# A change to a kernel

A Trainium2 kernel in raw Bass. Each change is traced through the code before it is run; then its result is given, and at the end why.

## The inputs

From the reference program:

~~~python
D_MODEL = 1024
BATCH = 1
SEQ = 512
DEPTH = 1
HEAD_DIM = 64
NSA_HEADS = 8
NSA_KV_HEADS = 2
SWA_HEADS = 8
SWA_KV_HEADS = 2
N_HEADS = NSA_HEADS + SWA_HEADS
MIX_WIDTH = N_HEADS * HEAD_DIM
CMP_LEN = 32
CMP_STRIDE = 16
CMP_HIDDEN = 128
SEL_LEN = 64
N_SEL = 16
NSA_WINDOW = 512
NSA_Q_BLOCK = 64
SWA_WINDOW = 128
SWA_Q_BLOCK = 128
D_FF = 2816
CONV_W = 3
PLE_DIM = 256
RMS_EPS = 1e-6
NEG_INF = -1e30
FORCE_BONUS = 1e6
NSA_Q_W = NSA_HEADS * HEAD_DIM
NSA_KV_W = NSA_KV_HEADS * HEAD_DIM
NSA_GATE_W = 3 * NSA_HEADS
SWA_Q_W = SWA_HEADS * HEAD_DIM
SWA_KV_W = SWA_KV_HEADS * HEAD_DIM
IN_SPLITS = [NSA_Q_W] + [NSA_KV_W] * 6 + [NSA_GATE_W, SWA_Q_W, SWA_KV_W, SWA_KV_W]
IN_WIDTH = sum(IN_SPLITS)
IN_SPLIT_POINTS = [int(v) for v in np.cumsum(IN_SPLITS)[:-1]]
DEPTH_2 = 2
CTX_LEN = 256
GRID_W = 64
N_MIXERS = 2
N_LAYERS_A = (DEPTH_2 + 1) // 2
N_LAYERS_B = DEPTH_2 // 2
BRANCH_WIDTH = D_MODEL
DA_HEAD_DIM = 64
DA_HEADS = BRANCH_WIDTH // (2 * DA_HEAD_DIM)
def setup_inputs(seed=0):
    out = dict(first_inputs(seed))
    for name, value in second_inputs(seed + 1).items():
        if name != "x":
            out[name + "_2"] = value
    return out
def setup_inputs(seed=0):
    import zlib
    import numpy as np
    out = dict(_drawn_inputs(seed))
    spreads = {}
    factors = {'cmp_pe_k': 8.0,
     'cmp_pe_v': 5.615,
     'attn_post_g': 3.562,
     'mlp_pre_g': 3.393,
     'conv_b': 8.0,
     'mlp_post_g': 5.152,
     'ada_b_2': 4.837,
     'pre_g_2': 3.731,
     'post_g_2': 4.706,
     'a_lambda_2': 3.996,
     'a_subln_g_2': 6.148,
     'b_qk_g_2': 8.0}
    for name, (base, spread) in spreads.items():
        noise = np.random.default_rng([zlib.crc32(name.encode()), seed]).standard_normal(out[name].shape)
        drawn = base * np.exp(spread * noise) if base else spread * noise
        out[name] = __import__('jax').numpy.asarray(drawn.astype(out[name].dtype))
    for name, factor in factors.items():
        out[name] = (out[name] * factor).astype(out[name].dtype)
    return out
~~~

## The kernel

This version passes the check below. Parts that the changes do not touch are left out, as marked.

~~~python
import math
import numpy as np
import concourse.bass as bass
from concourse import mybir
F32 = mybir.dt.float32
F32R = mybir.dt.float32r
I32 = mybir.dt.int32
ALU = mybir.AluOpType
ACT = mybir.ActivationFunctionType
AX = mybir.AxisListType
P = 128
S = 512
C = 256
D = 1024
KD = D // P
TX, TC = S // P, C // P
TA = TX + TC
T6 = TA * P
HD = 64
GD = 128
# ... lines 21 to 23 left out
PE_IN = 256
KP = PE_IN // P
# ... lines 26 to 29 left out
EPS = 1e-6
BIG = 1e30
LAM_INIT = 0.8 - 0.6 * math.exp(-0.3 * 0)
# ... lines 33 to 35 left out
Q_SCALES = [-(HD ** -0.5) / SLOPES[8 + i] for i in range(8)] + [-(HD ** -0.5) / SLOPES[i] for i in range(8)]
# ... lines 37 to 46 stand in the diff
        self.h, self.name, self.n, self.known, self.seen = nc.alloc_semaphore(name), name, 0, known, {}
    def up(self, event=None, by=1):
        self.n += by
        if event is not None:
            self.seen[event] = self.n
        return self.h, by
    def at(self, event):
        if self.known is None:
            return self.h, 1
        return self.h, self.known[self.name][event]
    def now(self):
        assert self.n > 0, self.name
        return self.h, self.n
# ... lines 60 to 82 left out
        self.nc, self.offset = nc, offset
    def tile(self, name, shape, dtype=F32):
        t = self.nc.alloc_sbuf_tensor_at(name, shape, dtype, offset=self.offset)
        self.offset += -(-4 * math.prod(shape[1:]) // 32) * 32
        return t
class Kernel:
    def __init__(self, nc, ins, outs, known):
        self.nc, self.ins, self.outs = nc, ins, outs
        self.sig = {n: Signal(nc, n, known) for n in SIGNALS}
        self.x_dram = nc.dram_tensor("x_scratch", [P, TX, D], F32).ap()
        self.gate_dram = nc.dram_tensor("gate_scratch", [3, D], F32).ap()
# ... lines 94 to 103 left out
    def lay_memory(self):
        nc = self.nc
        self.ps = nc.alloc_psum_tensor("ps", [P, 8, 512], F32)
# ... lines 107 to 109 left out
        self.ident, self.newton, self.small = m.tile("ident", [P, P]), m.tile("newton", [P, 8]), m.tile("small", [P, 8])
        self.ones, self.gsub = self.small[:, 0:1], self.small[:, 1:3]
        self.gx, self.cvec = m.tile("gx", [P, 4, KD]), m.tile("cvec", [P, 2, KD])
        self.halves, self.stat = m.tile("halves", [P, 2, 20]), m.tile("stat", [P, 2, 20])
        self.squares_y = m.tile("squares_y", [P, TX, 2])
        self.csil, self.adab = m.tile("csil", [P, 2, KD]), m.tile("adab", [P, 2, 3 * KD])
        self.postg, self.mod = m.tile("post_gains", [P, 2, KD]), m.tile("mod", [P, 4, 3 * KD])
# ... lines 117 to 120 left out
        self.acc, self.piece = m.tile("mod_acc", [P, 2, 512]), m.tile("mod_piece", [P, 3, 512])
# ... lines 122 to 163 left out
        self.y4 = m.tile("y4", [P, TX, D])
        self.post4 = m.tile("post4", [P, D])
        assert m.offset <= base + 32768
        m = Memory(nc, after_h)
        self.h6 = m.tile("h6_hi", [P, KD, T6], F32R), m.tile("h6_lo", [P, KD, T6], F32R)
        after_h6 = m.offset
        self.prow, self.pcol = m.tile("p_rows", [P, TX, PE_IN]), m.tile("p_cols", [P, KP, S])
# ... lines 171 to 176 stand in the diff
        self.v6, self.z6 = m.tile("v6", [P, 2, TA, P]), m.tile("z6", [P, T6])
        self.rot, self.rot2 = m.tile("rot6", [P, 4, 2, HD]), m.tile("rot6b", [P, 4, HD])
        assert m.offset <= after_h
# ... lines 180 to 188 left out
        m = Memory(nc, base + 8 * D)
        self.junkk, self.ssk = m.tile("junk_k", [P, GD]), m.tile("ssk", [P, 2, 12])
        m = Memory(nc, after_h - 32768)
        self.first_kv8 = m.tile("w_kv8_hi", [P, KD, 512], F32R), m.tile("w_kv8_lo", [P, KD, 512], F32R)
# ... lines 193 to 198 stand in the diff
        self.x7, self.post7 = m.tile("x7", [P, TA, D]), m.tile("post7", [P, 2, D])
        late = Memory(nc, m.offset)
        self.y7, self.tmp7 = m.tile("y7", [P, 2, D]), m.tile("tmp7", [P, 2, 512])
# ... lines 202 to 214 left out
    def x4(self, t):
        return self.x4a[:, t, :] if t < TX - 1 else self.x4b[:, :]
# ... lines 217 to 221 left out
        ins, w = self.ins, []
# ... lines 223 to 227 left out
        for nh in range(2):
# ... lines 229 to 232 left out
        for nh in range(2):
# ... lines 234 to 237 left out
        for nh in range(2):
            w.append((("gate", nh), [(0, 512, ins["w_ple_gate"][:, nh * 512:(nh + 1) * 512])], 0, KD))
        for hd in range(8):
            w.append((("head", hd), [(P * j, P, a_in[:, hd * P + j * D:hd * P + j * D + P]) for j in range(4)], 0, KD))
        for nh in range(2):
# ... lines 243 to 248 left out
        for nh in range(2):
# ... lines 250 to 263 left out
    def accs(self, layer, j):
        return self.acc1[:, j, :, :] if (layer, j) < (0, EARLY_MOD) else self.acc
    def xin(self):
        return self.ins["x"].rearrange("(t p) d -> p t d", p=P)
    def ctx_in(self):
# ... lines 269 to 274 stand in the diff
    def chunks(self, b, row4=4):
# ... lines 276 to 324 left out
def pool_program(k, pool):
# ... lines 326 to 330 left out
        pool.tensor_scalar(k.rows1[:, t, :], k.rows1[:, t, :], k.stat[:, 1, t:t + 1], None, ALU.mult).then_inc(*s["scaled"].up(("x1", t)))
    pair = 0
    for i, (tile, pieces, row0, chunks) in enumerate(k.weights):
# ... lines 334 to 336 left out
        for q in range(0, chunks, 2):
# ... lines 338 to 341 left out
            if q == 0:
                if tile == ("ff", 0):
                    pool.wait_ge(*s["o_lo"].at(6 * TX - 1))
                elif tile == ("kv8",):
                    pool.wait_ge(*s["y_lo"].at(7))
                elif k.before_in_slot[tile] is not None:
# ... lines 348 to 353 stand in the diff
                    pool.wait_ge(*s["roped8"].at(("kv8", TX + 1)))
            pool.tensor_scalar(hi, raw, 1.0, 0.0, ALU.mult, ALU.add).then_inc(*s["pool_step"].up())
            pool.wait_ge(*s["pool_step"].now())
            pool.tensor_tensor(lo, raw, hi, ALU.subtract).then_inc(*s["w_split"].up(pair))
# ... lines 358 to 367 left out
def pe_cols(k, pe, cols, tile, chunks, bank, c0, event, n=S):
# ... lines 369 to 373 left out
def pe_rows(k, pe, cols, tile, chunks, t, bank, c0, n, event, out0=0, start=True, stop=True, k0=0):
    for c in range(chunks):
        if c % 2 == 0:
            pe.wait_ge(*split_at(k, tile, c))
        a = [x[:, k0 + c, t * P:(t + 1) * P] for x in cols]
        m = three(pe, k.ps[:, bank, out0:out0 + n], a, k.hl(tile, c, c0, n), start and c == 0, stop and c == chunks - 1)
    m.then_inc(*k.sig["prod"].up(event))
def pe_turn(k, pe, row, bank, g, event):
    for j in range(4):
        c = (4 * g + j) * P
        m = pe.transpose(k.ps[:, bank, j * P:(j + 1) * P], row[:, c:c + P], k.ident[:, :])
    m.then_inc(*k.sig["turn_ps"].up(event))
# ... lines 386 to 415 left out
    return next(q for q in qs if slot in q.slots)
# ... lines 417 to 428 left out
    for hd in range(8):
        units += beside_units(hd)
    return units
def head_bank(k, unit):
    kind, hd, t = unit
    return EARLY[t] if kind == "row" and hd == 0 and t in EARLY else 5 + k.bank_order.index(unit) % 2
def head_read(unit):
    kind, hd, t = unit
# ... lines 437 to 628 left out
def pe_mod_sum(k, pe, layer, j, bank, c0=0):
# ... lines 630 to 632 left out
    for stream in range(2):
# ... lines 634 to 640 left out
    for stream in range(2):
# ... lines 642 to 650 left out
    def turn_out(t):
        pe.wait_ge(*s["scaled"].at(("out1", t)))
        if t == 0:
            pe.wait_ge(*s["o_lo"].at(6 * TX - 1))
        for g in range(2):
            if t > 0:
                pe.wait_ge(*s["turn_lo"].at(("h2", t - 1, g)))
            pe_turn(k, pe, k.rows1[:, t, :], 6 + g, g, ("h2", t, g))
# ... lines 659 to 664 left out
        for nh in range(2):
# ... lines 666 to 685 left out
def pe_gate_up(k, pe):
# ... lines 687 to 691 left out
    for j in range(1, N_FT):
        for i in range(4):
# ... lines 694 to 698 left out
            if i == 3 and j % 2 == 0:
                pe_mod_sum(k, pe, *GATE_UP_MOD[j // 2 - 1], bank)
                pe.wait_ge(*s["mod"].at(GATE_UP_MOD[j // 2 - 1]))
            pe_cols(k, pe, k.h1, ("ff", j), KD, bank, (i % 2) * FT + (i // 2) * P, ("ff", j, i))
def pe_down(k, pe):
    s = k.sig
    pe.wait_ge(*s["ff_lo"].at((N_FT - 1, 1)))
    pe_mod_end(k, pe, 0, 4)
    for nh in range(2):
        k0 = 0
        for i, c in enumerate(DOWN_PARTS):
# ... lines 710 to 794 stand in the diff
    m.then_inc(*s["head_turned"].up((hd, t)))
# ... lines 796 to 799 left out
        bank, i = head_bank(k, unit), k.bank_order.index(unit)
# ... lines 801 to 805 left out
        tile = ("head", h)
# ... lines 807 to 843 left out
def pe_head_at(k, pe, hd, i, j):
    s = k.sig
    if j == 0:
        pe.wait_ge(*s["head_mixed"].at((hd, i)))
# ... lines 848 to 854 stand in the diff
    m.then_inc(*s["head_at_ps"].up((hd, i, j)))
    k.at_before = (hd, i, j)
def pe_head_values(k, pe, hd, pair):
# ... lines 858 to 864 left out
        m = pe.matmul(out, k.v6[:, hd % 2, c, :], k.at6[:, c, :], start=c == chunks[0], stop=c == TA - 1)
# ... lines 866 to 886 stand in the diff
        for n in range(12):
# ... lines 888 to 901 left out
        for _ in beside:
# ... lines 903 to 907 left out
def pe_out0(k, pe):
    s = k.sig
    def turn_out(t):
        pe.wait_ge(*s["scaled"].at(("out3", t)))
        for g in range(2):
            if t > 0:
                pe.wait_ge(*s["turn_tmp"].at(("h8", t - 1, g)))
            pe_turn(k, pe, k.rows6[:, t % 2, :], 6 + g, g, ("h8", t, g))
# ... lines 916 to 919 left out
        for nh in range(2):
# ... lines 921 to 944 left out
    s, bank = k.sig, bank8(unit)
# ... lines 946 to 1028 left out
        half = len(chunks) // 2
# ... lines 1030 to 1046 left out
    for nh in range(2):
# ... lines 1048 to 1056 left out
        for nh in range(2):
# ... lines 1058 to 1061 left out
        for nh in range(2):
            part(t, nh, range(KD))
def act_turn(k, act, hi, bank, event, gain=None):
    s = k.sig
    act.wait_ge(*s["turn_ps"].at(event))
    if gain is None:
        act.activation(hi, k.chunks(bank), ACT.Copy, scale=1.0).then_inc(*s["turn_hi"].up(event))
        return
    for j in range(4):
        m = act.activation(hi[:, j, :], k.ps[:, bank, j * P:(j + 1) * P], ACT.Copy, scale=gain[:, j:j + 1])
    m.then_inc(*s["turn_hi"].up(event))
# ... lines 1073 to 1083 left out
def act_squares(k, act, x, junk, i, event):
    act.activation(junk[:, :], x, ACT.Square, accum_out=k.halves[:, 0, i:i + 1]).then_inc(*k.sig["sq"].up(event))
def act_scale(k, act, out, x, i, event):
    act.activation(out, x, ACT.Copy, scale=k.stat[:, 1, i:i + 1]).then_inc(*k.sig["scaled"].up(event))
# ... lines 1088 to 1098 left out
    s, ins = k.sig, k.ins
# ... lines 1100 to 1134 left out
    for _ in early[0]:
# ... lines 1136 to 1147 left out
    for _ in range(2):
# ... lines 1149 to 1155 left out
    for _ in early[1]:
# ... lines 1157 to 1203 left out
        before = quad_of(qs, slot - SLOTS_P)
# ... lines 1205 to 1274 left out
    def turn_out(t):
        for g in range(2):
            act_turn(k, act, k.h1[0][:, 4 * g:4 * g + 4, t * P:(t + 1) * P], 6 + g, ("h2", t, g), gain=k.gx[:, 1, 4 * g:4 * g + 4])
# ... lines 1278 to 1289 left out
    before = rows is not None and t > 0
# ... lines 1291 to 1306 left out
def act_gate_up(k, act):
# ... lines 1308 to 1313 left out
    mod = None
    for j in range(N_FT):
        if j % 2 == 0 and j < N_FT - 1:
            mod = act_mod_loads(k, act, *GATE_UP_MOD[j // 2], 2)
        for e in range(2):
# ... lines 1319 to 1327 left out
            act.activation(a_ps, a_ps, ACT.Tanh, scale=GELU_C).then_inc(*s["ff_th"].up((j, e)))
            act.wait_ge(*s["ff_gated"].at((j, e)))
            act.copy(k.g[0][:, f, :], u_ps).then_inc(*s["ff_hi"].up((j, e)))
            for _ in range(0 if j == N_FT - 1 else ((1, 3), (3, 2))[j % 2][e]):
                next(mod)
def act_mod_end(k, act, layer):
    s = k.sig
    for stream in range(2):
        n = 2 * layer + stream
# ... lines 1337 to 1343 stand in the diff
    act.wait_ge(*s["prod"].at(("ff", N_FT - 1, 3)))
    act.dma_start(k.post4[:, :], k.row(k.ins["mlp_post_g"])).then_inc(*s["post4_in"].up("all", 16))
    for t in range(TX - 1):
        act.dma_start(k.x4(t), k.x_dram[:, t, :]).then_inc(*s[f"x4_in{t}"].up("x", 16))
# ... lines 1348 to 1428 stand in the diff
        act.wait_ge(*s["head_valued"].at((hd - 2, 2)))
    act.copy(k.v6[:, hd % 2, t, :], k.ps[:, bank, 256:384]).then_inc(*s["head_v"].up((hd, t)))
def act_head_turned(k, act, hd, t):
    s, b, cols = k.sig, hd % 2, slice(t * P, (t + 1) * P)
    turned = k.ps[:, 7, :].rearrange("p (v n) -> p v n", v=4)
    act.wait_ge(*s["head_turned"].at((hd, t)))
    act.activation(k.q6[0:HD, b, :, cols], turned[0:HD, 0:2, :], ACT.Copy, scale=-(HD ** -0.5))
    act.activation(k.k6[:, b, :, cols], turned[:, 2:4, :], ACT.Copy, scale=1.0).then_inc(*s["head_hi"].up((hd, t)))
# ... lines 1437 to 1440 left out
        bank = head_bank(k, unit)
# ... lines 1442 to 1462 left out
    act.activation(x, k.outs6(), ACT.Ln, scale=1.0 / P, bias=k.lamt[:, 4:5]).then_inc(*s["head_ln"].up(hd))
    act.wait_ge(*s["head_ln"].at(hd))
    act.activation(x, x, ACT.Exp, scale=-0.5).then_inc(*s["head_rstd"].up(hd))
# ... lines 1466 to 1486 left out
def act_head_at(k, act, hd, i, j):
# ... lines 1488 to 1493 left out
    act.copy(k.at6[:, chunks[0]:chunks[-1] + 1, (t % 2) * P:(t % 2 + 1) * P],
# ... lines 1495 to 1512 stand in the diff
            for _ in range(n):
                next(beside, None)
# ... lines 1515 to 1538 left out
        for _ in beside:
# ... lines 1540 to 1556 left out
    def turn_out(t):
        gain, shift = k.modulated(1, t)
        for g in range(2):
            ks = slice(4 * g, 4 * g + 4)
            act_turn_shifted(k, act, k.h6[0][:, ks, t * P:(t + 1) * P], k.tmp7[:, g, :], 6 + g, ("h8", t, g),
                             ("h8", t - 1, g) if t > 0 else None, gain[:, ks], shift[:, ks])
# ... lines 1563 to 1585 left out
    s, bank = k.sig, bank8(("kv8", t))
# ... lines 1587 to 1602 left out
    s, bank = k.sig, bank8(unit)
    act.wait_ge(*s["prod"].at(unit))
    if unit[0] == "row8":
        _, pair, t = unit
# ... lines 1607 to 1699 left out
def dve_rsqrt(k, dve, out, ssq, count, event):
    for _ in dve_rsqrt_steps(k, dve, out, ssq, count, event):
        pass
def dve_inverse_rms(k, dve, i0, i1, event):
    dve_rsqrt(k, dve, k.stat[:, 1, i0:i1], k.halves[:, 0, i0:i1], D, event)
def dve_turn(k, dve, hi, lo, bank, event, gain=None):
    s = k.sig
    dve.wait_ge(*s["turn_hi"].at(event))
    if gain is None:
        dve.tensor_tensor(lo, k.chunks(bank), hi, ALU.subtract).then_inc(*s["turn_lo"].up(event))
        return
    for j in range(4):
        m = dve.scalar_tensor_tensor(lo[:, j, :], k.ps[:, bank, j * P:(j + 1) * P], gain[:, j:j + 1], hi[:, j, :], ALU.mult, ALU.subtract)
    m.then_inc(*s["turn_lo"].up(event))
def dve_turn_shifted(k, dve, hi, lo, tmp, event):
    s = k.sig
    dve.wait_ge(*s["turn_hi"].at(event))
    dve.tensor_tensor(lo, tmp.rearrange("p (k n) -> p k n", k=4), hi, ALU.subtract).then_inc(*s["turn_lo"].up(event))
# ... lines 1718 to 1743 left out
    for _ in dve_mod_steps(k, dve, 0, 0, 3):
# ... lines 1745 to 1770 left out
    for _ in dve_mod_steps(k, dve, 0, 1, 3):
# ... lines 1772 to 1825 left out
    gate = k.gates[:, :, g * 12:(g + 1) * 12].rearrange("p t (e b) -> p t e b", b=3)[:, :, :, 0]
# ... lines 1827 to 1885 left out
def dve_mod_steps(k, dve, layer, j, slots):
    s = k.sig
    yield
    for c in range(KD):
# ... lines 1890 to 1899 left out
        for stream in range(2):
            acc, w, piece = k.accs(layer, j)[:, stream, :], k.csil[:, stream, c:c + 1], k.pieces(layer, j)[:, i, :]
# ... lines 1902 to 1909 left out
def dve_mod_sum(k, dve, layer, j, bank, c0=0):
    s = k.sig
    dve.wait_ge(*s["acc_ps"].at((layer, j)))
    dve.tensor_tensor(k.mod[:, 2 * layer:2 * layer + 2, j * 4:j * 4 + 4], k.ps[:, bank, c0:c0 + 8].rearrange("p (s c) -> p s c", s=2),
                      k.adab[:, layer:layer + 1, j * 4:j * 4 + 4].to_broadcast([P, 2, 4]), ALU.add).then_inc(*s["mod"].up((layer, j)))
def dve_mod_end(k, dve, layer, bank):
    s = k.sig
    for stream in range(2):
        n = 2 * layer + stream
        m = k.mod[:, n, :]
        dve.wait_ge(*s["mod"].at((layer, 5)))
        dve.scalar_tensor_tensor(m[:, KD:2 * KD], m[:, KD:2 * KD], 1.0, k.gx[:, 2 + layer, :], ALU.add, ALU.mult)
        dve.tensor_tensor(m[:, 2 * KD:3 * KD], m[:, 2 * KD:3 * KD], k.postg[:, layer, :], ALU.mult).then_inc(*s["mod_end"].up(n))
# ... lines 1923 to 1929 stand in the diff
    dve_inverse_rms(k, dve, 2 * t, 2 * t + (2 if before else 1), (tag, t))
    dve.wait_ge(*s["rms"].at((tag, t)))
    for name, event in loads:
# ... lines 1933 to 1936 left out
    m.then_inc(*s["dve_step"].up())
# ... lines 1938 to 1942 left out
def dve_project_out(k, dve):
    s = k.sig
    def turn_out(t):
        for g in range(2):
            ks = slice(4 * g, 4 * g + 4)
            dve_turn(k, dve, *(x[:, ks, t * P:(t + 1) * P] for x in k.h1), 6 + g, ("h2", t, g), gain=k.gx[:, 1, ks])
# ... lines 1949 to 1955 left out
def dve_gate_up(k, dve):
    s = k.sig
    dve.wait_ge(*s["conv_in"].at("all"))
    mod = None
    for j in range(N_FT):
        if j % 2 == 0 and j < N_FT - 1:
            mod = dve_mod_steps(k, dve, *GATE_UP_MOD[j // 2], 2)
        if j % 2 == 0 and j > 0:
            dve_mod_sum(k, dve, *GATE_UP_MOD[j // 2 - 1], ff_bank(j, 3))
        for e in range(2):
# ... lines 1966 to 1968 left out
            dve.scalar_tensor_tensor(ce[:, 1:S], a_ps[:, 0:S - 1], k.conv[:, 1, f:f + 1], ce[:, 1:S], ALU.mult, ALU.add).then_inc(*s["dve_step"].up())
# ... lines 1970 to 1979 left out
            dve.tensor_tensor(k.g[1][:, f, :], u_ps, k.g[0][:, f, :], ALU.subtract).then_inc(*s["ff_lo"].up((j, e)))
            for _ in range(0 if j == N_FT - 1 else ((1, 3), (3, 2))[j % 2][e]):
                next(mod)
def dve_down(k, dve):
    s = k.sig
    dve_mod_end(k, dve, 0, 4)
    for b in DOWN_MOD.values():
# ... lines 1987 to 2044 stand in the diff
    shape = [P, n, half]
    a = sin.rearrange("p (o n) -> p o n", o=1)
    if s["dve_step"].n > 0:
        dve.wait_ge(*s["dve_step"].now())
# ... lines 2049 to 2051 left out
    dve.tensor_tensor(t2[:, :, half:2 * half], x[:, :, 0:half], a[:, :, half:2 * half].to_broadcast(shape), ALU.mult).then_inc(*s["dve_step"].up())
    dve.wait_ge(*s["dve_step"].now())
    if len(out.shape) == 3:
        return dve.tensor_tensor(out, t1, t2, ALU.add)
    dve.tensor_tensor(out[:, :, 1, :], t1, t2, ALU.add).then_inc(*s["dve_step"].up())
    dve.wait_ge(*s["dve_step"].now())
    return dve.tensor_tensor(out[:, :, 0, :], t1, t2, ALU.add)
def dve_head_rows(k, dve, hd, t):
    s = k.sig
# ... lines 2061 to 2069 stand in the diff
    turned = k.ps[:, 7, :].rearrange("p (v n) -> p v n", v=4)
    dve.wait_ge(*s["head_hi"].at((hd, t)))
    dve.scalar_tensor_tensor(k.q6[HD:P, b, :, cols], turned[HD:P, 0:2, :], -(HD ** -0.5), k.q6[0:HD, b, :, cols], ALU.mult, ALU.subtract)
    dve.tensor_tensor(k.k6lo[:, b, :, cols], turned[:, 2:4, :], k.k6[:, b, :, cols], ALU.subtract).then_inc(*s["head_ready"].up((hd, t)))
# ... lines 2074 to 2077 left out
        bank = head_bank(k, unit)
# ... lines 2079 to 2114 left out
def dve_head_y(k, dve, hd):
# ... lines 2116 to 2118 left out
    out = k.y6[:, hd, :] if hd < 7 else k.z6[:, :]
# ... lines 2120 to 2140 stand in the diff
            for _ in range(n):
                next(beside, None)
# ... lines 2143 to 2157 left out
        for _ in beside:
# ... lines 2159 to 2164 left out
def dve_out0(k, dve):
    s = k.sig
    def turn_out(t):
        for g in range(2):
            ks = slice(4 * g, 4 * g + 4)
            dve_turn_shifted(k, dve, *(x[:, ks, t * P:(t + 1) * P] for x in k.h6), k.tmp7[:, g, :], ("h8", t, g))
# ... lines 2171 to 2206 left out
    s, step, bank = k.sig, k.sig["dve_step"], bank8(unit)
# ... lines 2208 to 2212 left out
    _, pair, t = unit
    half = GD // 2
# ... lines 2215 to 2232 left out
    dve.tensor_reduce(f[:, 0:1], bank_view(k, [0, 1], P, 384), AX.XY, ALU.max).then_inc(*s["dve_step"].up())
# ... lines 2234 to 2256 left out
    half = GD // 2
# ... lines 2258 to 2278 left out
    for _ in dve_roots8(k, dve, 0):
# ... lines 2280 to 2316 left out
    for name, hd in (("a", HD), ("b", GD)):
# ... lines 2318 to 2348 left out
    ins = {n: nc.dram_tensor("in_" + n, a.shape, mybir.dt.from_np(a.dtype), kind="ExternalInput").ap()
           for n, a in arrays.items()}
    outs = {"out": nc.dram_tensor("out_0", (S, D), F32, kind="ExternalOutput").ap()}
# ... lines 2352 to 2358 left out
    for _ in range(2):
# ... lines 2360 to 2363 left out
~~~

## The check

Each version is built for the chip and then run in the instruction-level simulator with its race detector on. The run must end, and the outputs must be finite and agree with the reference within bounds. A version can fail by a data race, a semaphore race, a deadlock, NaN or inf, wrong values, a read of memory that it has not written, or a refusal by the build. The simulator fills memory that was never written with NaN and refuses most reads of bytes that still belong to an earlier tile.

## Change 1, to the kernel above

~~~diff
--- before.py
+++ after.py
@@ -37,10 +37,12 @@
 SLOTS_P = 8
 EARLY_MOD = 2
 GATE_UP_MOD = ((0, 2), (0, 3), (0, 4), (0, 5), (1, 0))
-DOWN_MOD = {6: (1, 1), 12: (1, 2), 18: (1, 3), 24: (1, 4), 30: (1, 5)}
+DOWN_MOD = {8: (1, 1), 14: (1, 2), 22: (1, 3), 28: (1, 4)}
+GATE_MOD = (1, 5)
+GATE_MOD_CHUNKS = (1, 1, 1, 2, 2, 1, 0, 0)
 CMP_AT = 3 * CMP_W
 CMP_PAD = 7 * CMP_W
-DOWN_PARTS = (8, 6, 4, 4)
+DOWN_PARTS = (4, 4, 6, 8)
 Y0 = TA + 2
 class Signal:
     def __init__(self, nc, name, known):
@@ -171,6 +173,9 @@
         self.wple, self.th = m.tile("w_ple", [P, KP, D]), m.tile("gate_tanh", [P, 2, 512])
         self.ctx5, self.junk5 = m.tile("ctx5", [P, TC, D]), m.tile("junk5", [P, D])
         self.x4b, self.tmp5 = m.tile("x4b", [P, D]), m.tile("tmp5", [P, 2, 512])
+        self.lam_in, self.lam_junk = m.tile("lam_in", [P, 4 * HD]), m.tile("lam_junk", [P, 2, HD])
+        self.end_col = m.tile("end_col", [P, P])
+        after_gate = m.offset
         m = Memory(nc, base)
         self.rows6 = Memory(nc, base).tile("rows6", [P, 2, D])
         self.y6, self.p6 = m.tile("y6", [P, 7, T6]), m.tile("p6", [P, 3, T6])
@@ -193,6 +198,7 @@
         m = Memory(nc, after_h6)
         self.q6, self.k6 = m.tile("q6", [P, 2, 2, T6], F32R), m.tile("k6_hi", [P, 2, 2, T6], F32R)
         self.k6lo, self.at6 = m.tile("k6_lo", [P, 2, 2, T6], F32R), m.tile("p6_turned", [P, TA, 256])
+        assert m.offset >= after_gate
         self.cosa, self.sina, self.lamt = m.tile("cos_a", [P, TX, HD // 2]), m.tile("sin_a", [P, TX, HD]), m.tile("lam", [P, 8])
         self.st6 = m.tile("st6", [P, 4, 8])
         m = Memory(nc, after_h6)
@@ -269,6 +275,8 @@
         return self.ins["ctx_2"].rearrange("(t p) d -> p t d", p=P)
     def row(self, v):
         return v.rearrange("(a n) -> a n", a=1).partition_broadcast(P)
+    def end_place(self, n):
+        return self.acc[0:KD, n, 0:P] if n < 2 else self.end_col[0:KD, :]
     def modulated(self, layer, t):
         m = self.mod[:, 2 * layer + (t >= TX), :]
         return m[:, KD:2 * KD], m[:, 0:KD]
@@ -348,6 +356,10 @@
                     pool.wait_ge(*s["prod"].at(product_behind(k.before_in_slot[tile])))
                 if tile == ("ff", 1):
                     pool.wait_ge(*s["rms"].at(("y1", "x", TX - 1)))
+                if tile == ("gate", 1):
+                    pool.wait_ge(*s["y_added"].at(TX - 1))
+                if tile == ("head", 1):
+                    pool.wait_ge(*s["rms"].at(("x4", TX - 1)))
                 if tile == ("q8", 0):
                     pool.wait_ge(*s["rms"].at(("y3", "x", TA - 1)))
                 if tile == ("z8", 0):
@@ -710,85 +722,105 @@
             for t in range(TX):
                 if nh == 1 and i == 0:
                     pe.wait_ge(*s["y_half"].at((0, t)))
+                if nh == 1 and i == 3 and t == TX - 1:
+                    pe.wait_ge(*s["mod"].at((1, 4)))
+                    pe_gate_turn_in(k, pe, 0)
                 pe_rows(k, pe, k.g, ("down", nh, i), c, t, t, 0, 512, ("down", nh, i, t), start=k0 == 0, stop=k0 + c == KF, k0=k0)
                 b = DOWN_MOD.get((4 * nh + i) * TX + t)
                 if b is not None:
                     pe.wait_ge(*(s["mod"].at((1, b[1] - 1)) if b != (1, 1) else s["end_copied"].at(1)))
                     pe_mod_sum(k, pe, *b, 4)
             k0 += c
+GATE_UNITS = [(t, nh) for nh in range(2) for t in range(TX)]
+def gate_before(u, back=2):
+    return GATE_UNITS[u - back] if u >= back else None
+def pe_gate_turn_in(k, pe, t):
+    s = k.sig
+    pe.wait_ge(*s["y_added"].at(t))
+    for g in range(2):
+        if t > 0:
+            pe.wait_ge(*s["turn_lo"].at(("in2", t - 1, g)))
+        pe_turn(k, pe, k.x4(t), 4 + g, g, ("in2", t, g))
+def out_turn_bank(t, g):
+    return 6 if g == 0 else 7 if t >= TX else 5
+def pe_gate_turn_out(k, pe, t):
+    s = k.sig
+    row = k.y4[:, t, :] if t < TX else k.ctx5[:, t - TX, :]
+    pe.wait_ge(*s["scaled"].at(("h6", t)))
+    for g in range(2):
+        if t == TX:
+            pe.wait_ge(*s["pcol"].at(g))
+        elif t == 0 and g == 1:
+            pe.wait_ge(*s["turn_lo"].at(("in2", TX - 1, 1)))
+        else:
+            pe.wait_ge(*s["turn_tmp"].at(("h6", {TX + 1: TX, 0: TX + 1}.get(t, t - 1), g)))
+        pe_turn(k, pe, row, out_turn_bank(t, g), g, ("h6", t, g))
 def pe_gate(k, pe):
     s = k.sig
-    def turn_in(t):
-        pe.wait_ge(*s["y_added"].at(t))
-        for g in range(2):
-            if t == 0:
-                pe.wait_ge(*s["mod"].at((1, 5)))
+    for u, (t, nh) in enumerate(GATE_UNITS):
+        if u + 1 < TX:
+            pe_gate_turn_in(k, pe, u + 1)
+        pe.wait_ge(*s["turn_lo"].at(("in2", t, 1)))
+        before = gate_before(u)
+        pe.wait_ge(*(s["gate_th"].at(before) if before is not None else s["y_half"].at((1, u))))
+        pe_rows(k, pe, k.h6, ("gate", nh), KD, t, u % 2, 0, 512, ("gate", t, nh))
+        if u == 0:
+            pe.wait_ge(*s["p_in"].at("all"))
+            for c in range(KP):
+                for j in range(TX):
+                    m = pe.transpose(k.ps[:, 6 + c, j * P:(j + 1) * P], k.prow[:, j, c * P:(c + 1) * P], k.ident[:, :])
+                m.then_inc(*s["p_ps"].up(c))
+            pe.wait_ge(*s["pcol"].at(1))
+        pe.wait_ge(*(s["gate_x"].at(before) if before is not None else s["y_half"].at((1, 2 + u))))
+        for c in range(KP):
+            m = pe.matmul(k.ps[:, 2 + u % 2, :], k.pcol[:, c, t * P:(t + 1) * P], k.wple[:, c, nh * 512:(nh + 1) * 512],
+                          start=c == 0, stop=c == KP - 1)
+        m.then_inc(*s["ple_ps"].up((t, nh)))
+        if u in (2, 3):
+            pe_gate_turn_out(k, pe, TX + u - 2)
+        if u >= 5:
+            pe_gate_turn_out(k, pe, u - 5)
+        if u == 6:
+            pe.wait_ge(*s["turn_lo"].at(("in2", TX - 1, 0)))
+            pe_mod_sum(k, pe, *GATE_MOD, 4)
+        if u == 7:
+            pe_mod_end(k, pe, 1, 4)
+EARLY = {TX: 4, TX + 1: 0, 0: 2, 1: 1, 2: 3}
+FIRST_ORDER = (TX, TX + 1, 0, 1, 2, 3)
+def tile_before(hd, t):
+    if hd == 0:
+        i = FIRST_ORDER.index(t)
+        return (0, FIRST_ORDER[i - 1]) if i > 0 else None
+    return (hd, t - 1) if t > 0 else (hd - 1, FIRST_ORDER[-1] if hd == 1 else TA - 1)
+def last_tile(hd):
+    return FIRST_ORDER[-1] if hd == 0 else TA - 1
+def pe_heads_first(k, pe):
+    s = k.sig
+    def row(t):
+        pe.wait_ge(*s["turn_lo"].at(("h6", t, 1)))
+        if t in EARLY:
+            bank = EARLY[t]
+            if bank == 4:
+                pe.wait_ge(*s["end_copied"].at(2))
             else:
-                pe.wait_ge(*s["turn_lo"].at(("in2", t - 1, g)))
-            pe_turn(k, pe, k.x4(t), 4 + g, g, ("in2", t, g))
-    def turn_p():
-        pe.wait_ge(*s["p_in"].at("all"))
-        for c in range(KP):
-            for t in range(TX):
-                m = pe.transpose(k.ps[:, 6 + c, t * P:(t + 1) * P], k.prow[:, t, c * P:(c + 1) * P], k.ident[:, :])
-            m.then_inc(*s["p_ps"].up(c))
-        pe.wait_ge(*s["pcol"].at(0))
-        pe_mod_end(k, pe, 1, 6)
-    outs = []
-    def turn_out(t):
-        row = k.y4[:, t, :] if t < TX else k.ctx5[:, t - TX, :]
-        pe.wait_ge(*s["scaled"].at(("h6", t)))
-        for g in range(2):
-            if not outs:
-                pe.wait_ge(*(s["end_copied"].at(2) if g == 0 else s["pcol"].at(1)))
-            else:
-                pe.wait_ge(*s["turn_tmp"].at(("h6", outs[-1], g)))
-            pe_turn(k, pe, row, 6 + g, g, ("h6", t, g))
-        outs.append(t)
-    pe.wait_ge(*s["y_half"].at((1, TX - 1)))
-    turn_in(0)
-    for t in range(TX):
-        if t + 1 < TX:
-            if t + 1 == 1:
-                pe.wait_ge(*s["y_added"].at(1))
-                turn_p()
-            turn_in(t + 1)
-        pe.wait_ge(*s["turn_lo"].at(("in2", t, 1)))
-        for nh in range(2):
-            if t > 0:
-                pe.wait_ge(*s["gate_th"].at((t - 1, nh)))
-            pe_rows(k, pe, k.h6, ("gate", nh), KD, t, nh, 0, 512, ("gate", t, nh))
-            pe.wait_ge(*s["pcol"].at(1))
-            if t > 0:
-                pe.wait_ge(*s["gate_x"].at((t - 1, nh)))
-            for c in range(KP):
-                m = pe.matmul(k.ps[:, 2 + nh, :], k.pcol[:, c, t * P:(t + 1) * P], k.wple[:, c, nh * 512:(nh + 1) * 512],
-                              start=c == 0, stop=c == KP - 1)
-            m.then_inc(*s["ple_ps"].up((t, nh)))
-            if t >= 2 and nh == 1:
-                turn_out(TX + t - 2)
-            if t >= 2 and nh == 0:
-                turn_out(t - 2)
-    turn_out(TX - 2)
-    pe_heads_ahead(k, pe)
-    turn_out(TX - 1)
-def pe_heads_ahead(k, pe):
-    s = k.sig
-    for t, b in ((0, 0), (1, 1), (2, 2), (TX, 3), (TX + 1, 4)):
-        pe.wait_ge(*s["turn_lo"].at(("h6", t, 1)))
-        if b < 2:
-            pe.wait_ge(*s["gate_th"].at((TX - 1, b)))
-        elif b < 4:
-            pe.wait_ge(*s["gate_x"].at((TX - 1, b - 2)))
+                pe.wait_ge(*s["gate_th" if bank < 2 else "gate_x"].at((TX - 2 + bank % 2, 1)))
         else:
-            pe.wait_ge(*s["turn_lo"].at(("in2", TX - 1, 0)))
-        pe_rows(k, pe, k.h6, ("head", 0), KD, t, b, 0, 384, ("row", 0, t))
-EARLY = {0: 0, 1: 1, 2: 2, TX: 3, TX + 1: 4}
+            bank = head_bank(k, ("row", 0, t))
+        pe_rows(k, pe, k.h6, ("head", 0), KD, t, bank, 0, 384, ("row", 0, t))
+    row(TX)
+    row(TX + 1)
+    pe_gate_turn_out(k, pe, TX - 1)
+    pe.wait_ge(*s["turn_tmp"].at(("h6", TX + 1, 1)))
+    for i, t in enumerate(FIRST_ORDER[2:]):
+        pe_head_turn(k, pe, 0, FIRST_ORDER[i])
+        row(t)
+    for t in FIRST_ORDER[4:]:
+        pe_head_turn(k, pe, 0, t)
 def pe_head_turn(k, pe, hd, t):
     s = k.sig
     pe.wait_ge(*s["head_roped" if t < TX else "head_plain"].at((hd, t)))
-    if (hd, t) != (0, 0):
-        pe.wait_ge(*s["head_ready"].at((hd, t - 1) if t > 0 else (hd - 1, TA - 1)))
+    if tile_before(hd, t) is not None:
+        pe.wait_ge(*s["head_ready"].at(tile_before(hd, t)))
     for v in range(4):
         x = k.rot[:, v, :, :].rearrange("p a n -> p (a n)")
         m = pe.transpose(k.ps[:, 7, v * P:(v + 1) * P], x, k.ident[:, :])
@@ -848,7 +880,7 @@
     if s["head_at_ps"].n > 0:
         pe.wait_ge(*s["head_at"].at(k.at_before))
     else:
-        pe.wait_ge(*s["head_v"].at((0, TX + 1)))
+        pe.wait_ge(*s["head_v"].at((0, TX)))
     for a, c in enumerate(head_turns(i)[j]):
         c0 = c * P if HEAD_TILES[i] < TX else (c - TX) * P
         m = pe.transpose(k.ps[:, 4, a * P:(a + 1) * P], k.p6[:, i % 2, c0:c0 + P], k.ident[:, :])
@@ -866,21 +898,16 @@
     m.then_inc(*s["head_valued"].up((hd, pair)))
 def pe_heads(k, pe):
     s = k.sig
-    for t in range(TA):
-        if t == 3:
-            pe.wait_ge(*s["turn_lo"].at(("h6", TX - 1, 1)))
-            pe_rows(k, pe, k.h6, ("head", 0), KD, t, head_bank(k, ("row", 0, t)), 0, 384, ("row", 0, t))
-        if t > 0:
-            pe_head_turn(k, pe, 0, t - 1)
-    pe_head_turn(k, pe, 0, TA - 1)
+    pe_heads_first(k, pe)
     pe.wait_ge(*s["lam"].at("lam"))
     for hd in range(8):
         beside = pe_beside(k, pe, hd)
         def fill(n):
             for _ in range(n):
                 next(beside, None)
-        pe.wait_ge(*s["head_ready"].at((hd, TA - 1)))
+        pe.wait_ge(*s["head_ready"].at((hd, last_tile(hd))))
         if hd == 0:
+            pe.wait_ge(*s["head_v"].at((0, TX + 1)))
             for t in EARLY:
                 if t < TX:
                     pe.wait_ge(*s["head_roped"].at((0, t)))
@@ -1337,7 +1364,7 @@
         if n == 3:
             continue
         act.wait_ge(*s["end_copied"].at(n))
-        act.dma_start(k.gate_dram[n, :].rearrange("(k p) -> k p", k=KD), k.acc[0:KD, stream, 0:P]).then_inc(*s["gate_out"].up(n, 16))
+        act.dma_start(k.gate_dram[n, :].rearrange("(k p) -> k p", k=KD), k.end_place(n)).then_inc(*s["gate_out"].up(n, 16))
 def act_down(k, act):
     s = k.sig
     act_mod_end(k, act, 0)
@@ -1348,81 +1375,94 @@
     loads = (step for b in DOWN_MOD.values() for step in act_mod_loads(k, act, *b, 3))
     for nh in range(2):
         if nh == 0:
-            for _ in range(2 * (KD + 1) + 4):
+            for _ in range(2 * (KD + 1) + 1):
                 next(loads)
         else:
             for _ in loads:
                 pass
         for t in range(TX):
+            if nh == 1 and t == TX - 1:
+                act_gate_turn_in(k, act, 0)
             act.wait_ge(*s["prod"].at(("down", nh, 3, t)))
             half = k.y4[:, t, nh * 512:(nh + 1) * 512]
             act.activation(half, k.ps[:, t, :], ACT.Square, accum_out=k.squares_y[:, t, nh:nh + 1]).then_inc(*s["act_step"].up())
             act.wait_ge(*s["act_step"].now())
             act.activation(half, k.ps[:, t, :], ACT.Copy).then_inc(*s["y_half"].up((nh, t)))
     act.dma_start(k.x4(TX - 1), k.x_dram[:, TX - 1, :]).then_inc(*s[f"x4_in{TX - 1}"].up("x", 16))
+def act_gate_turn_in(k, act, t):
+    for g in range(2):
+        act_turn(k, act, k.h6[0][:, 4 * g:4 * g + 4, t * P:(t + 1) * P], 4 + g, ("in2", t, g))
+def act_gate_turn_out(k, act, t):
+    gain, shift = k.modulated(0, t)
+    for g in range(2):
+        ks = slice(4 * g, 4 * g + 4)
+        before = {TX: None, TX + 1: TX, 0: TX + 1}.get(t, t - 1)
+        act_turn_shifted(k, act, k.h6[0][:, ks, t * P:(t + 1) * P], k.tmp5[:, g, :], out_turn_bank(t, g), ("h6", t, g),
+                         ("h6", before, g) if before is not None else None, gain[:, ks], shift[:, ks])
+def act_gate_squares(k, act, t):
+    s = k.sig
+    act.wait_ge(*s["gate_x"].at((t, 1)))
+    act.dma_start(k.x_dram[:, t, :], k.x4(t)).then_inc(*s["x_out"].up(("4", t), 16))
+    act_squares(k, act, k.x4(t), k.y4[:, t, :], t, ("x4", t))
+def act_gate_scale(k, act, t):
+    act.wait_ge(*k.sig["rms"].at(("x4", t)))
+    act_scale(k, act, k.y4[:, t, :], k.x4(t), t, ("h6", t))
+def act_gate_context(k, act):
+    s = k.sig
+    act.wait_ge(*s["ctx_in"].at("all"))
+    for t in range(TC):
+        if t > 0:
+            act.wait_ge(*s["sq"].at(("ctx", t - 1)))
+        act_squares(k, act, k.ctx5[:, t, :], k.junk5, TX + t, ("ctx", t))
+    act.wait_ge(*s["rms"].at("ctx"))
+    for t in range(TC):
+        act_scale(k, act, k.ctx5[:, t, :], k.ctx5[:, t, :], TX + t, ("h6", TX + t))
 def act_gate(k, act):
     s = k.sig
     act.dma_start(k.prow[:, :, :], k.ins["p"].rearrange("(t p) d -> p t d", p=P)).then_inc(*s["p_in"].up("all", 16))
     act.dma_start(k.wple[:, :, :], k.ins["w_ple"].rearrange("(k p) n -> p k n", p=P)).then_inc(*s["p_in"].up("all", 16))
     act.dma_start(k.ctx5[:, :, :], k.ctx_in()).then_inc(*s["ctx_in"].up("all", 16))
-    def turn_in(t):
-        for g in range(2):
-            act_turn(k, act, k.h6[0][:, 4 * g:4 * g + 4, t * P:(t + 1) * P], 4 + g, ("in2", t, g))
-    outs = []
-    def turn_out(t):
-        gain, shift = k.modulated(0, t)
-        for g in range(2):
-            ks = slice(4 * g, 4 * g + 4)
-            act_turn_shifted(k, act, k.h6[0][:, ks, t * P:(t + 1) * P], k.tmp5[:, g, :], 6 + g, ("h6", t, g),
-                             ("h6", outs[-1], g) if outs else None, gain[:, ks], shift[:, ks])
-        outs.append(t)
-    def norm_x(t):
-        act.wait_ge(*s["gate_x"].at((t, 1)))
-        act_squares(k, act, k.x4(t), k.y4[:, t, :], t, ("x4", t))
-        act.wait_ge(*s["rms"].at(("x4", t)))
-        act_scale(k, act, k.y4[:, t, :], k.x4(t), t, ("h6", t))
-    def norm_context():
-        act.wait_ge(*s["ctx_in"].at("all"))
-        for t in range(TC):
-            if t > 0:
-                act.wait_ge(*s["sq"].at(("ctx", t - 1)))
-            act_squares(k, act, k.ctx5[:, t, :], k.junk5, TX + t, ("ctx", t))
-        act.wait_ge(*s["rms"].at("ctx"))
-        for t in range(TC):
-            act_scale(k, act, k.ctx5[:, t, :], k.ctx5[:, t, :], TX + t, ("h6", TX + t))
-    turn_in(0)
-    for t in range(TX):
-        if t + 1 < TX:
-            if t + 1 == 1:
-                for c in range(KP):
-                    act.wait_ge(*s["p_ps"].at(c))
-                    act.copy(k.pcol[:, c, :], k.ps[:, 6 + c, :]).then_inc(*s["pcol"].up(c))
-                act_mod_end(k, act, 1)
-            turn_in(t + 1)
-        for nh in range(2):
-            act.wait_ge(*s["prod"].at(("gate", t, nh)))
-            if t > 0:
-                act.wait_ge(*s["gate_x"].at((t - 1, nh)))
-            act.activation(k.th[:, nh, :], k.ps[:, nh, :], ACT.Tanh, scale=0.5).then_inc(*s["gate_th"].up((t, nh)))
-            if t >= 2 and nh == 1:
-                turn_out(TX + t - 2)
-            if t >= 2 and nh == 0:
-                turn_out(t - 2)
-        act.wait_ge(*s["gate_x"].at((t, 1)))
-        act.dma_start(k.x_dram[:, t, :], k.x4(t)).then_inc(*s["x_out"].up(("4", t), 16))
-        if t > 0:
-            norm_x(t - 1)
-        else:
-            norm_context()
-    turn_out(TX - 2)
-    norm_x(TX - 1)
-    turn_out(TX - 1)
+    loads = act_mod_loads(k, act, *GATE_MOD, 3)
+    next(loads)
+    for u, (t, nh) in enumerate(GATE_UNITS):
+        if u + 1 < TX:
+            act_gate_turn_in(k, act, u + 1)
+        if u == 0:
+            act.dma_start(k.cosa[:, :, :], k.ins["cos_a"]).then_inc(*s["tabs_in"].up("all", 16))
+            act.dma_start(k.sina[:, :, :], k.ins["sin_a"]).then_inc(*s["tabs_in"].up("all", 16))
+            act.dma_start(k.lam_in[:, :], k.row(k.ins["a_lambda_2"])).then_inc(*s["tabs_in"].up("all", 16))
+            for c in range(KP):
+                act.wait_ge(*s["p_ps"].at(c))
+                act.copy(k.pcol[:, c, :], k.ps[:, 6 + c, :]).then_inc(*s["pcol"].up(c))
+        if u == 1:
+            act_gate_context(k, act)
+        if u == 4:
+            act.wait_ge(*s["lam"].at("dots"))
+            act.activation(k.lamt[:, 2:4], k.lamt[:, 0:2], ACT.Exp).then_inc(*s["act_step"].up("lam"))
+        if u >= 5:
+            act_gate_squares(k, act, u - 5)
+            act_gate_scale(k, act, u - 5)
+        act.wait_ge(*s["prod"].at(("gate", t, nh)))
+        if gate_before(u) is not None:
+            act.wait_ge(*s["gate_x"].at(gate_before(u)))
+        act.activation(k.th[:, u % 2, :], k.ps[:, u % 2, :], ACT.Tanh, scale=0.5).then_inc(*s["gate_th"].up((t, nh)))
+        if u in (2, 3):
+            act_gate_turn_out(k, act, TX + u - 2)
+        if 5 <= u < 7:
+            act_gate_turn_out(k, act, u - 5)
+        for _ in range(GATE_MOD_CHUNKS[u]):
+            next(loads)
+    act_gate_squares(k, act, TX - 1)
+    act_gate_turn_out(k, act, TX - 2)
+    act_gate_scale(k, act, TX - 1)
+    act_mod_end(k, act, 1)
 def act_head_rows(k, act, hd, t):
     s = k.sig
     bank = head_bank(k, ("row", hd, t))
     act.wait_ge(*s["prod"].at(("row", hd, t)))
     if t >= TX:
-        act.wait_ge(*s["head_turned"].at((hd, t - 1)))
+        if tile_before(hd, t) is not None:
+            act.wait_ge(*s["head_turned"].at(tile_before(hd, t)))
         x = k.ps[:, bank, 0:256].rearrange("p (v o n) -> p v o n", v=4, o=1)
         act.copy(k.rot[:, :, :, :], x.to_broadcast([P, 4, 2, HD])).then_inc(*s["head_plain"].up((hd, t)))
     if hd >= 2 and t == 0:
@@ -1495,18 +1535,13 @@
              k.ps[:, 4, 0:P * len(chunks)].rearrange("p (c n) -> p c n", n=P)).then_inc(*s["head_at"].up((hd, i, j)))
 def act_heads(k, act):
     s = k.sig
-    act.wait_ge(*s["turn_lo"].at(("h6", TX - 1, 1)))
-    act.wait_ge(*s["x_out"].at(("4", TX - 1)))
-    act.dma_start(k.cosa[:, :, :], k.ins["cos_a"]).then_inc(*s["tabs_in"].up("all", 16))
-    act.dma_start(k.sina[:, :, :], k.ins["sin_a"]).then_inc(*s["tabs_in"].up("all", 16))
-    act.dma_start(k.p6[:, 0, 0:4 * HD], k.row(k.ins["a_lambda_2"])).then_inc(*s["tabs_in"].up("all", 16))
-    act.wait_ge(*s["lam"].at("dots"))
-    act.activation(k.lamt[:, 2:4], k.lamt[:, 0:2], ACT.Exp).then_inc(*s["act_step"].up("lam"))
-    for t in range(TA):
-        act_head_rows(k, act, 0, t)
-        if t > 0:
-            act_head_turned(k, act, 0, t - 1)
-    act_head_turned(k, act, 0, TA - 1)
+    act_head_rows(k, act, 0, FIRST_ORDER[0])
+    act_gate_turn_out(k, act, TX - 1)
+    for i, t in enumerate(FIRST_ORDER):
+        if i > 0:
+            act_head_rows(k, act, 0, t)
+            act_head_turned(k, act, 0, FIRST_ORDER[i - 1])
+    act_head_turned(k, act, 0, FIRST_ORDER[-1])
     for hd in range(8):
         beside = act_beside(k, act, hd)
         def fill(n):
@@ -1923,7 +1958,7 @@
         if n == 3:
             continue
         dve.wait_ge(*s["end_ps"].at(n))
-        dve.tensor_copy(k.acc[0:KD, stream, 0:P], k.ps[0:KD, bank, 0:P]).then_inc(*s["end_copied"].up(n))
+        dve.tensor_copy(k.end_place(n), k.ps[0:KD, bank, 0:P]).then_inc(*s["end_copied"].up(n))
 def dve_add(k, dve, tag, t, x, yt, bank, gain, before, loads):
     s = k.sig
     dve.wait_ge(*s["sq"].at((tag, "y", t)))
@@ -1987,58 +2022,79 @@
         for _ in dve_mod_steps(k, dve, *b, 3):
             pass
         dve_mod_sum(k, dve, *b, 4)
-    dve.wait_ge(*s["y_half"].at((1, TX - 1)))
-    dve.tensor_tensor(k.stat[:, 0, Y0:Y0 + TX], k.squares_y[:, :, 0], k.squares_y[:, :, 1], ALU.add).then_inc(*s["dve_step"].up())
+    for t in range(TX):
+        if t == 2:
+            dve_gate_turn_in(k, dve, 0)
+        if t < TX - 1:
+            dve_gate_y(k, dve, t)
+def dve_gate_y(k, dve, t):
+    s = k.sig
+    y0 = Y0 + t
+    dve.wait_ge(*s["y_half"].at((1, t)))
+    dve.tensor_tensor(k.stat[:, 0, y0:y0 + 1], k.squares_y[:, t, 0:1], k.squares_y[:, t, 1:2], ALU.add).then_inc(*s["dve_step"].up())
     dve.wait_ge(*s["dve_step"].now())
-    dve_rsqrt(k, dve, k.stat[:, 1, Y0:Y0 + TX], k.stat[:, 0, Y0:Y0 + TX], D, "y")
+    dve_rsqrt(k, dve, k.stat[:, 1, y0:y0 + 1], k.stat[:, 0, y0:y0 + 1], D, ("y", t))
+    dve.wait_ge(*s["post4_in"].at("all"))
+    dve.wait_ge(*s[f"x4_in{t}"].at("x"))
+    dve.wait_ge(*s["rms"].at(("y", t)))
+    dve.scalar_tensor_tensor(k.y4[:, t, :], k.y4[:, t, :], k.stat[:, 1, y0:y0 + 1], k.post4[:, :], ALU.mult, ALU.mult).then_inc(*s["dve_step"].up())
+    dve.wait_ge(*s["dve_step"].now())
+    dve.tensor_tensor(k.x4(t), k.x4(t), k.y4[:, t, :], ALU.add).then_inc(*s["y_added"].up(t))
+def dve_gate_turn_in(k, dve, t):
+    for g in range(2):
+        ks = slice(4 * g, 4 * g + 4)
+        dve_turn(k, dve, *(x[:, ks, t * P:(t + 1) * P] for x in k.h6), 4 + g, ("in2", t, g))
+def dve_gate_turn_out(k, dve, t):
+    for g in range(2):
+        ks = slice(4 * g, 4 * g + 4)
+        dve_turn_shifted(k, dve, *(x[:, ks, t * P:(t + 1) * P] for x in k.h6), k.tmp5[:, g, :], ("h6", t, g))
+def dve_gate_rms(k, dve, t):
+    dve.wait_ge(*k.sig["sq"].at(("x4", t)))
+    dve_inverse_rms(k, dve, t, t + 1, ("x4", t))
 def dve_gate(k, dve):
     s = k.sig
-    def add_y(t):
-        dve.wait_ge(*s["post4_in"].at("all"))
-        dve.wait_ge(*s[f"x4_in{t}"].at("x"))
-        dve.wait_ge(*s["rms"].at("y"))
-        dve.scalar_tensor_tensor(k.y4[:, t, :], k.y4[:, t, :], k.stat[:, 1, Y0 + t:Y0 + t + 1], k.post4[:, :], ALU.mult, ALU.mult).then_inc(*s["dve_step"].up())
-        dve.wait_ge(*s["dve_step"].now())
-        dve.tensor_tensor(k.x4(t), k.x4(t), k.y4[:, t, :], ALU.add).then_inc(*s["y_added"].up(t))
-    def turn_in(t):
-        for g in range(2):
-            ks = slice(4 * g, 4 * g + 4)
-            dve_turn(k, dve, *(x[:, ks, t * P:(t + 1) * P] for x in k.h6), 4 + g, ("in2", t, g))
-    def turn_out(t):
-        for g in range(2):
-            ks = slice(4 * g, 4 * g + 4)
-            dve_turn_shifted(k, dve, *(x[:, ks, t * P:(t + 1) * P] for x in k.h6), k.tmp5[:, g, :], ("h6", t, g))
-    add_y(0)
-    turn_in(0)
-    for t in range(TX):
-        if t + 1 < TX:
-            if t + 1 == 1:
-                add_y(1)
-                dve_mod_end(k, dve, 1, 6)
-            turn_in(t + 1)
-        for nh in range(2):
-            if nh == 0 and t + 2 < TX:
-                add_y(t + 2)
-            dve.wait_ge(*s["gate_th"].at((t, nh)))
-            dve.wait_ge(*s["ple_ps"].at((t, nh)))
-            dve.scalar_tensor_tensor(k.th[:, nh, :], k.th[:, nh, :], 1.0, k.ps[:, 2 + nh, :], ALU.add, ALU.mult).then_inc(*s["dve_step"].up())
-            dve.wait_ge(*s["dve_step"].now())
-            half = k.x4(t)[:, nh * 512:(nh + 1) * 512]
-            dve.scalar_tensor_tensor(half, k.th[:, nh, :], 0.5, half, ALU.mult, ALU.add).then_inc(*s["gate_x"].up((t, nh)))
-            if t >= 2 and nh == 1:
-                turn_out(TX + t - 2)
-            if t >= 2 and nh == 0:
-                turn_out(t - 2)
-        if t > 0:
-            dve.wait_ge(*s["sq"].at(("x4", t - 1)))
-            dve_inverse_rms(k, dve, t - 1, t, ("x4", t - 1))
-        else:
+    mod = dve_mod_steps(k, dve, *GATE_MOD, 3)
+    next(mod)
+    for u, (t, nh) in enumerate(GATE_UNITS):
+        if u + 1 < TX:
+            dve_gate_turn_in(k, dve, u + 1)
+        if u == 0:
+            dve_gate_y(k, dve, TX - 1)
+        if u == 1:
             dve.wait_ge(*s["sq"].at(("ctx", TC - 1)))
             dve_inverse_rms(k, dve, TX, TA, "ctx")
-    turn_out(TX - 2)
-    dve.wait_ge(*s["sq"].at(("x4", TX - 1)))
-    dve_inverse_rms(k, dve, TX - 1, TX, ("x4", TX - 1))
-    turn_out(TX - 1)
+        if u >= 5:
+            dve_gate_rms(k, dve, u - 5)
+        if u == 6:
+            dve_mod_sum(k, dve, *GATE_MOD, 4)
+        dve.wait_ge(*s["gate_th"].at((t, nh)))
+        dve.wait_ge(*s["ple_ps"].at((t, nh)))
+        dve.scalar_tensor_tensor(k.th[:, u % 2, :], k.th[:, u % 2, :], 1.0, k.ps[:, 2 + u % 2, :], ALU.add, ALU.mult).then_inc(*s["dve_step"].up())
+        dve.wait_ge(*s["dve_step"].now())
+        half = k.x4(t)[:, nh * 512:(nh + 1) * 512]
+        dve.scalar_tensor_tensor(half, k.th[:, u % 2, :], 0.5, half, ALU.mult, ALU.add).then_inc(*s["gate_x"].up((t, nh)))
+        if u in (2, 3):
+            dve_gate_turn_out(k, dve, TX + u - 2)
+        if 5 <= u < 7:
+            dve_gate_turn_out(k, dve, u - 5)
+        for _ in range(GATE_MOD_CHUNKS[u]):
+            next(mod)
+        if u == 3:
+            dve_lambda(k, dve)
+        if u == 4:
+            dve.wait_ge(*s["act_step"].at("lam"))
+            dve.tensor_scalar(k.lamt[:, 0:1], k.lamt[:, 3:4], LAM_INIT, k.lamt[:, 2:3], ALU.subtract, ALU.subtract).then_inc(*s["lam"].up("lam"))
+    dve_gate_rms(k, dve, TX - 1)
+    dve_gate_turn_out(k, dve, TX - 2)
+    dve_mod_end(k, dve, 1, 4)
+def dve_lambda(k, dve):
+    s = k.sig
+    dve.wait_ge(*s["tabs_in"].at("all"))
+    for j in range(2):
+        m = dve.tensor_tensor_reduce(k.lam_junk[:, j, :], k.lam_in[:, 2 * j * HD:(2 * j + 1) * HD],
+                                     k.lam_in[:, (2 * j + 1) * HD:(2 * j + 2) * HD], 1.0, 0.0, ALU.mult, ALU.add, k.lamt[:, j:j + 1])
+    m.then_inc(*s["lam"].up("dots"))
+    dve.memset(k.lamt[:, 4:5], EPS)
 def dve_rope(k, dve, out, t1, t2, x, cos, sin, half):
     s = k.sig
     n = x.shape[1]
@@ -2061,9 +2117,8 @@
     dve.wait_ge(*s["head_v"].at((hd, t)))
     if t < TX:
         x = k.ps[:, head_bank(k, ("row", hd, t)), 0:256].rearrange("p (v n) -> p v n", v=4)
-        prev = (hd, t - 1) if t > 0 else (hd - 1, TA - 1)
-        if prev[0] >= 0:
-            dve.wait_ge(*s["head_turned"].at(prev))
+        if tile_before(hd, t) is not None:
+            dve.wait_ge(*s["head_turned"].at(tile_before(hd, t)))
         dve_rope(k, dve, k.rot[:, :, :, :], k.rot[:, :, 0, :], k.rot2[:, :, :], x, k.cosa[:, t, :], k.sina[:, t, :], HD // 2).then_inc(*s["head_roped"].up((hd, t)))
 def dve_head_turned(k, dve, hd, t):
     s, b, cols = k.sig, hd % 2, slice(t * P, (t + 1) * P)
@@ -2120,21 +2175,14 @@
     dve.scalar_tensor_tensor(out, k.z6[:, :], k.gsub[:, 1:2], k.y6sq(hd), ALU.mult, ALU.mult).then_inc(*s["head_y"].up(hd))
 def dve_heads(k, dve):
     s = k.sig
-    dve.wait_ge(*s["tabs_in"].at("all"))
-    for j in range(2):
-        m = dve.tensor_tensor_reduce(k.rot2[:, j, :], k.p6[:, 0, 2 * j * HD:(2 * j + 1) * HD],
-                                     k.p6[:, 0, (2 * j + 1) * HD:(2 * j + 2) * HD], 1.0, 0.0, ALU.mult, ALU.add, k.lamt[:, j:j + 1])
-    m.then_inc(*s["lam"].up("dots"))
-    dve.wait_ge(*s["lam"].at("dots"))
-    dve.memset(k.lamt[:, 4:5], EPS)
-    dve.wait_ge(*s["act_step"].at("lam"))
-    dve.tensor_scalar(k.lamt[:, 0:1], k.lamt[:, 3:4], LAM_INIT, k.lamt[:, 2:3], ALU.subtract, ALU.subtract).then_inc(*s["lam"].up("lam"))
     dve.wait_ge(*s["lam"].at("lam"))
-    for t in range(TA):
+    dve_gate_turn_out(k, dve, TX - 1)
+    for i, t in enumerate(FIRST_ORDER):
         dve_head_rows(k, dve, 0, t)
-        if t > 0:
-            dve_head_turned(k, dve, 0, t - 1)
-    dve_head_turned(k, dve, 0, TA - 1)
+        if i > 0:
+            dve_head_turned(k, dve, 0, FIRST_ORDER[i - 1])
+    dve_head_turned(k, dve, 0, FIRST_ORDER[-1])
+    dve.wait_ge(*s["x_out"].at(("4", TX - 1)))
     for hd in range(8):
         beside = dve_beside(k, dve, hd)
         def fill(n):
~~~

### Trace

1. The diff, in order.
- Constants: `DOWN_MOD` has four entries, `GATE_MOD = (1, 5)` is new, and `DOWN_PARTS` is reversed to (4, 4, 6, 8).
- Memory: `lam_in`, `lam_junk`, `end_col` and the mark `after_gate`; an assert after `at6`; `end_place`.
- Pool: waits for `("gate", 1)` on `y_added` and for `("head", 1)` on `rms`.
- PE: first turn-in inside the down loop (banks 4, 5); gate units run nh-major; turn-outs use banks 6, 5 and 7; head 0 tiles run in order 4, 5, 0, 1, 2, 3.
- ACT: the same reorder; tables and lambda loaded at u = 0; `act_mod_end` reads `end_place(n)`.
- DVE: `y` handled tile by tile, lambda inside the gate, `end_place` written, `x_out` wait moved to just before the head loop.

2. Space, in bytes from `after_h6`. `prow` 0–4096, `pcol` to 8192, `wple` to 16384, `th` to 20480, `ctx5` to 28672, `junk5` to 32768, `x4b` to 36864, `tmp5` to 40960, `lam_in` to 41984, `lam_junk` to 42496, `end_col` to 43008. The head side: `q6` 0–12288, `k6` to 24576, `k6lo` to 36864, `at6` (6·256·4 = 6144) to 43008. `assert m.offset >= after_gate` compares 43008 with 43008 and holds. `cosa`, `sina` and `lamt` start beyond every gate buffer, so loading them early does not hit those buffers.

3. Down parts: k0 = 0, 4, 8, 14, ending at 22 = KF, all even, so the pair splits still line up. Do the moved sums hang? Indices 8, 14, 22, 28 are (nh 0, i 2, t 0), (0, 3, 2), (1, 1, 2), (1, 3, 0). ACT makes 19 steps in nh 0: nine for (1,1), nine for (1,2), one of (1,3). DVE needs PE index 8 before (1,2) and index 14 before (1,3); neither needs a later ACT action than those already issued. The remaining ACT loads need index 22, which PE reaches after `y_half(0, t)`. No cycle.

4. The early turn-in. At nh 1, i 3, t 3, PE waits `mod (1,4)` and `y_added(0)`. DVE gives that from `y_half(1, 0)`, which needs only product 28. ACT calls `act_gate_turn_in(k, act, 0)` before waiting for product t 3, matching PE. Does the write into `h6` meet a read of `g` by the last product? The placement of `g` is in left-out lines. If `g` began at `after_h`, the t = 0 columns of `h6` lie at 3072·k with length 512, hence at 0 or 1024 modulo 2048, while the t = 3 columns of `g` start at 1536. Under that layout they are disjoint; nothing printed shows a conflict.

5. Gate units. u 0 is (0,0), u 3 (3,0), u 4 (0,1), u 7 (3,1). u 0 uses bank 0 after `y_half(1,0)` and bank 2 after `y_half(1,2)`; u 1 takes 1 and 3. u 6 waits for `gate_th` and `gate_x` of (0,1), which is u 4, the previous user of banks 0 and 2. Pool's wait on `y_added(3)` for `("gate", 1)` is met by DVE in u 0, and that tile is first needed at u 4. No cycle.

6. Turn-outs and the last modulation. At u 6 PE needs `scaled ("h6", 1)`; ACT gives it after `gate_x(1,1)` (u 5) and DVE's rms, which precedes `dve_mod_sum`. PE then makes `acc_ps` in bank 4, after `turn_lo ("in2", 3, 0)`. At u 7, `pe_mod_end` uses bank 4 after the sum, and DVE reaches `dve_mod_end` after turn-out 2, issued by PE earlier in u 7. Chunks sum to 8, plus the first `next` making 9, as the gate-up schedule also counts (4 + 5). Bank 5 for tile 0 waits on the last turn-in's `turn_lo`; bank 7 is guarded by `pcol(1)`.

7. Lambda. DVE waits `tabs_in`, reduces `lam_in` and raises `dots`; ACT waits for that, and `act_step "lam"` orders ACT's read before DVE overwrites `lamt[:, 0:1]`. The removed `dots` wait stood before a memset of column 4, disjoint from 0:2. The operands are SBUF ones. Closed.

8. Head 0 over dying gate buffers. With b = 0, `k6` covers 12288–18432 (`wple`, `th`). The first head turn comes on PE after `pe_gate_turn_out(3)`, whose `scaled` rests on `gate_x(3,1)`: DVE is done with `th`, and PE with `wple` and `pcol`. `k6lo` b = 0 covers 24576–30720 (`ctx5[1]`, `junk5`), both finished. `x4b` lies in `k6lo` b = 1, written only from head 1; DVE waits `x_out ("4", 3)` before the head loop. Covered.

9. The top of the region. `lam_in` and `lam_junk` lie under `at6`; PE waits `lam "lam"` before the head loop, so their uses are over. `end_col` is 42496–43008, relative to `at6` 5632–6144, exactly `at6[:, 5, 128:256]`. Its users: DVE copies in and raises `end_copied(2)`; ACT, last in `act_gate`, runs `act.dma_start(k.gate_dram[n, :]..., k.end_place(n)).then_inc(*s["gate_out"].up(n, 16))`. That DMA reads `end_col` on partitions 0–7.

10. Who orders the read before the overwrite? ACT later issues `act.copy(k.at6[:, chunks[0]:chunks[-1] + 1, (t % 2) * P:(t % 2 + 1) * P], ...)`. For an odd tile whose chunks include context chunk 5, it writes those bytes. Here the full `gate_out` count would prove the DMA has read them: the Trainium skill's DMA page says the ordering available is the completion semaphore, and program order on the issuing engine is none. PE's `end_copied(2)` wait covers the DVE write alone. DVE's `x_out ("4", 3)` belongs to an earlier, separate DMA. No printed line on the path into head 0 waits `gate_out(2)`.

11. Could a left-out line wait for it? The old source was `k.acc`, outside `at6`, so `gate_out(2)` was needed before reading `gate_dram[2]`, not before the `at6` copies. That row is the gate of layer 1's x stream, while the heads belong to layer 0; its reader would come later. Lines 1488–1493 of `act_head_at` are hidden, and the diff adds nothing there.

12. Weighing. Slots, banks, lambda and the order of units close. The riskiest access is the `gate_out(2)` read of `end_col` against ACT's first write of `at6[:, 5, 128:256]`: a missing order on every schedule, though values may well be right because much work lies between. Second, and weaker, is the unseen overlap of `g` with the early `h6` write. The forecast is a data race, subject to a hidden `gate_out` wait.

Verdict before the run: it fails with a data race (chance of passing: 34 in 100).

### Result

The version failed with a data race.

~~~text
RaceCondition: Single-core race (core 0)
WRITE(p6_turned_150) without proper synchronization with prior op READ(end_col_126) that updates gate_out to 48, but this WRITE only waited on gate_out >= 32. The prior op is SDMA packets on HWDGE queue of Activation (qActDynamicHW) engines 0,1,2,3,4,5,6,7 (#145 on engine 0).
Prior Instruction I-12194 : ACT DMACopy wait:S[end_copied]>=3 out=[dt.float32@gate_scratch_set+2048:[[128, 8], [1, 128]]] in=[dt.float32@end_col_126_set:[[128, 8], [1, 128]]] queue=qActDynamicHW mode=Copy oob_is_err=True cce_op=AluOpType.bypass single_packet=False ant_dge_precooked=True  update:S[gate_out]+=16
Current Instruction I-12278 : ACT TensorCopy wait:S[head_at_ps]>=4 out=[dt.float32@p6_turned_150_set+1152:[[1536, 128], [256, 2], [1, 128]]] in=[dt.float32@ps_set+2048:[[4096, 128], [1, 256]]]  update:S[head_at]++1
~~~

## Why change 1 failed

Another version passed the same check. Against the failing version:

~~~diff
--- before.py
+++ after.py
@@ -1542,6 +1542,7 @@
             act_head_rows(k, act, 0, t)
             act_head_turned(k, act, 0, FIRST_ORDER[i - 1])
     act_head_turned(k, act, 0, FIRST_ORDER[-1])
+    act.wait_ge(*s["gate_out"].at(2))
     for hd in range(8):
         beside = act_beside(k, act, hd)
         def fill(n):
~~~

The message names the pair. In `act_mod_end(k, act, 1)`, for n = 2, ACT issues the DMA that reads `k.end_place(n)`, now `end_col`, and raises `gate_out` to 48. The old source was `k.acc`.

From `after_h6`, `end_col` occupies bytes 42496 to 43008. `at6` occupies 36864 to 43008, so `end_col` is its elements 1408 to 1535. I-12278, the `act.copy` into `k.at6`, starts at element 1152 with two runs of 128 at step 256. Its second run is 1408 to 1535, exactly those bytes, on all 128 partitions. The DMA reads partitions 0 to 7.

ACT issued the DMA first, but issue order does not show that the read ended. The PE wait on `end_copied` covers only the DVE write. The largest wait ordered before the copy is `gate_out` 32. The Trainium skill's DMA page makes the completion semaphore the available ordering, and that rule decides the case.

The repair's `act.wait_ge(*s["gate_out"].at(2))` stands on ACT before every `at6` copy and requires 48. It cures the race. On a chip a late DMA could send attention data into row 2 of `gate_dram`. Nothing but the elapsed work makes that unlikely (not run).

The trace in hindsight. The forecast was right, with the cause found. Step 9 decided it by placing `end_col` at `at6[:, 5, 128:256]`, and step 10 by finding that no printed wait covers the read; the message's element 1152 plus 256 gives the same 1408. 

Step 11's doubt about hidden lines is settled: the write had only `gate_out` 32 behind it. Step 4 rested on a supposed place for `g`, whose layout is left out. The passing version keeps that early `h6` write and passes, so the simulator found no conflict there, which settles nothing about the chip. Step 8 left out `tmp5`, also under `at6`; the passing version keeps it.

To carry over. When a change moves the source of an outgoing DMA into bytes that a later phase reuses, look for a wait on that DMA's full completion count before the first overwrite. When the overwrite is a compute instruction's, as here, a wait on the copy that filled the source, or issue order on the same engine, does not cover the read.
